# A change to a kernel

A Trainium2 kernel in raw Bass. Each change is traced through the code before it is run; then its result is given, and at the end why.

## The inputs

From the reference program:

~~~python
D_MODEL = 1024
BATCH = 1
SEQ = 2048
DEPTH = 1
DEC_BATCH = 1
DEC_SEQ = 64
PAST_LEN = 128
CHUNK = 64
ATTN_HEADS = 4
ATTN_HEAD_DIM = D_MODEL // 16
D_ATTN_QK = ATTN_HEADS * 2 * ATTN_HEAD_DIM
D_ATTN = ATTN_HEADS * 2 * ATTN_HEAD_DIM
REC_HEADS = 4
REC_KEY_DIM = D_MODEL // 8
REC_VAL_DIM = D_MODEL // 8
D_REC_K = REC_HEADS * REC_KEY_DIM
D_REC = REC_HEADS * REC_VAL_DIM
D_MIX = D_ATTN + D_REC
SPLIT_SIZES = (D_ATTN_QK, D_ATTN_QK, D_ATTN, D_ATTN, D_REC_K, D_REC_K, D_REC, D_REC)
PROJ_WIDTH = 2 * D_ATTN_QK + 2 * D_ATTN + 2 * D_REC_K + 2 * D_REC
Q_BLOCK = 128
EPS = 1e-6
ATTN_SCALE = ATTN_HEAD_DIM ** -0.5
kernel_name = 'hybrid_diffattn_hgrn2_streaming'
_drawn_inputs = setup_inputs
def setup_inputs(seed: int = 0) -> dict:
    key = jax.random.key(seed)
    ks = jax.random.split(key, 13)
    nrm = jax.random.normal
    f32 = jnp.float32
    return {
        'x_prompt': nrm(ks[0], (BATCH, SEQ, D_MODEL), f32),
        'x_sample': nrm(ks[1], (DEC_BATCH, DEC_SEQ, D_MODEL), f32),
        'cache_k': nrm(ks[2], (DEPTH, DEC_BATCH, PAST_LEN, ATTN_HEADS, 2 * ATTN_HEAD_DIM), f32),
        'cache_v': nrm(ks[3], (DEPTH, DEC_BATCH, PAST_LEN, ATTN_HEADS, 2 * ATTN_HEAD_DIM), f32),
        'state_h': 0.5 * nrm(ks[4], (DEPTH, DEC_BATCH, REC_HEADS, REC_KEY_DIM, REC_VAL_DIM), f32),
        'norm_g': 1.0 + 0.02 * nrm(ks[5], (DEPTH, D_MODEL), f32),
        'w_in': nrm(ks[6], (DEPTH, D_MODEL, PROJ_WIDTH), f32) * D_MODEL ** -0.5,
        'lambda_qk': 0.1 * nrm(ks[7], (DEPTH, 4, ATTN_HEAD_DIM), f32),
        'subln_g': 1.0 + 0.02 * nrm(ks[8], (DEPTH, 2 * ATTN_HEAD_DIM), f32),
        'rec_lb': 0.1 * nrm(ks[9], (DEPTH + 1, D_REC_K), f32),
        'rec_norm_g': 1.0 + 0.02 * nrm(ks[10], (DEPTH, REC_VAL_DIM), f32),
        'w_out': nrm(ks[11], (DEPTH, D_MIX, D_MODEL), f32) * D_MIX ** -0.5,
        'final_g': 1.0 + 0.02 * nrm(ks[12], (D_MODEL,), f32),
    }
def setup_inputs(seed=0):
    import zlib
    import numpy as np
    out = dict(_drawn_inputs(seed))
    spreads = {}
    factors = {}
    for name, (base, spread) in spreads.items():
        noise = np.random.default_rng([zlib.crc32(name.encode()), seed]).standard_normal(out[name].shape)
        drawn = base * np.exp(spread * noise) if base else spread * noise
        out[name] = jnp.asarray(drawn.astype(out[name].dtype))
    for name, factor in factors.items():
        out[name] = (out[name] * factor).astype(out[name].dtype)
    return out
~~~

## The kernel

This version passes the check below. Parts that the changes do not touch are left out, as marked.

~~~python
from contextlib import ExitStack
import numpy as np
import concourse.bass as bass
from concourse import mybir
P = 128
D_MODEL = 1024
SEQ = 2048
DEC = 64
PAST = 128
HEADS = 4
HD = 64
VD = 128
CHUNK = 64
KT = D_MODEL // P
PT = SEQ // P
NT = PT + 1
SAMPLE = NT - 1
SLOTS = NT + 1
CACHE_SLOT = PT
# ... lines 20 to 22 left out
NX = NS + 2
EPS = 1e-6
SCALE = HD ** -0.5
LAM_INIT = 0.2
MASKED = -1e30
# ... lines 28 to 34 left out
def chunks_of(t):
    k0, n = keys_of(t)
    return [(k0 + c, min(512, n - c), c) for c in range(0, n, 512)]
def blocks_of(t, c):
    k0, w, _ = chunks_of(t)[c]
    return [(b, (k0 + b) // P, min(P, w - b)) for b in range(0, w, P)]
def lo_of(kt):
    if kt in LO_POOL:
        return "w_lo_pool", LO_POOL.index(kt) + 1
    return "w_lo_vec", kt + 1 - sum(j < kt for j in LO_POOL)
NCH = sum(len(chunks_of(t)) for t in range(NT))
T_USES = NCH + 3 * NT
QK_USES = 2 * NCH + 2 * NT
XRING = 3
RAWRING = 4
LO_POOL = (3, 6)
LO_PER = dict(w_lo_vec=KT - len(LO_POOL), w_lo_pool=len(LO_POOL))
EVEN, ODD = (NT + 1) // 2, NT // 2
PAIRS = PT // 2
def build(nc, x_prompt, x_sample, cache_k, cache_v, state_h, norm_g, w_in, lambda_qk, subln_g, rec_lb,
          rec_norm_g, w_out, final_g, y_prompt, y_sample, new_k_prompt, new_v_prompt, new_h_prompt,
          new_k_sample, new_v_sample, new_h_sample):
    f32, f32r, i32 = mybir.dt.float32, mybir.dt.float32r, mybir.dt.int32
    ALU, ACT, AX = mybir.AluOpType, mybir.ActivationFunctionType, mybir.AxisListType
    ctx = ExitStack()
    with ctx:
# ... lines 61 to 68 left out
        xs = nc.dram_tensor("xs", [NT, P, 2 * KT * P], f32).ap()
        mix = nc.dram_tensor("mix", [NT, P, 2, HEADS, VD], f32).ap()
        w_hi = sb("w_hi", [P, KT, 1024], f32r)
        w_lo = sb("w_lo", [P, KT, 1024], f32r)
        w_raw = sb("w_raw", [P, RAWRING, 1024])
        xr = sb("xr", [P, XRING, 2, KT, P], f32r)
        kp = sb("kp", [P, 2, SLOTS * P], f32r)
        vv = sb("vv", [P, SLOTS, VD])
        scores = sb("scores", [P, 2, SEQ])
        bias = sb("bias", [P, SEQ])
        at = sb("at", [P, 2, 512])
# ... lines 80 to 92 left out
        dd = sb("dd", [P, NX, P])
        xx = sb("xx", [P, NX, P])
# ... lines 95 to 105 left out
        junk_rows = (at[:, :, :].rearrange("p a c -> p (a c)"),
                     dd[:, 0:8, :].rearrange("p a c -> p (a c)"))
        x_raw = (w_raw[:, 0, :], w_raw[:, 3, :])
        x_norm, x_gain = w_raw[:, 1, :], w_raw[:, 2, :]
        w_raw0 = ([scores[:, m, 1024 * a:1024 * a + 1024] for m in range(2) for a in range(2)]
                  + [vv[:, 8 * a:8 * a + 8, :].rearrange("p k c -> p (k c)") for a in range(2)]
                  + [bias[:, 1024 * a:1024 * a + 1024] for a in range(2)])
        def raw_piece(weights, kt):
            return w_raw0[kt] if isinstance(weights, int) and weights == 0 else w_raw[:, kt % RAWRING, :]
        gains = kq[:, :, :, :].rearrange("p a n c -> p (a n c)")[:, 0:D_MODEL]
        heads_in = bias[:, :].rearrange("p (a c) -> p a c", a=2)
        rows_in = scores[:, 1, :].rearrange("p (a c) -> p a c", a=2)
        xn = vv[:, 0:2 * KT, :].rearrange("p (a k) c -> p a (k c)", a=2)
        kc = sb("kc", [P, P])
# ... lines 120 to 126 stand in the diff
        lb = sb("lb", [P, HEADS])
        oml = sb("oml", [P, HEADS])
        lbh = sb("lbh", [P, 2])
        lam = sb("lam", [P, 6])
        half = sb("half", [P, 2])
        ssq = sb("ssq", [P, 2])
# ... lines 133 to 143 left out
        pab = ps("pab")
# ... lines 145 to 147 left out
        PER = dict(
            w_hi_ready=KT, w_freed=KT - 1, proj_b=NT, proj_done=NT, a_evac=NT, b_evac=NT, qk_split=NT,
            nat_b=NT, pb_free=NT, z_ready=NT, gates=NT, rect_t=NT, q_t=NT, k_t=NT,
            t_evac=T_USES, qk_done=2 * NCH, kscore_done=NT, qk_free=QK_USES, neg_max=NT, prob_ready=NT,
            combined=NCH, at_t=NCH, pv_done=NT, cum_ready=NT, dist_ready=NT, decay_ready=NT, k_decayed=NT,
            q_decayed=NT, kd_t=NT, kd_evac=NT, rec_acc=NT, rec_out=NT, sumsq=NT, rs_ready=NT, fin_done=NT,
# ... lines 154 to 156 left out
        PRIME = dict(qk_split=1, pb_free=1, fin_done=1, qk_free=2, t_evac=2, gates=1,
                     k_out0=16, k_out1=16, v_out=16, mix_out0=16, mix_out1=16, h_out=16,
                     fo_mm=2, fo_add=2, y_out0=16, y_out1=16)
        PRIMED_BY = dict(gpsimd=("gates", "k_out0", "k_out1", "v_out", "mix_out0", "mix_out1", "h_out",
                                 "y_out0", "y_out1"),
                         vector=("qk_split", "pb_free", "fin_done", "qk_free", "fo_add"),
                         scalar=("t_evac",), tensor=("fo_mm",))
        assert sorted(PRIME) == sorted(sum(PRIMED_BY.values(), ()))
        S = {name: ctx.enter_context(nc.semaphore(name)) for name in list(PER) + [
            "x_in0", "x_in1", "gains_in", "const_in", "raw_in0", "raw_in1", "raw_in2", "raw_in3", "raw_in4", "raw_in5", "raw_in6", "raw_in7", "xs_out0",
            "xs_out1", "xs_out2", "xr_in0", "xr_in1", "xr_in2", "y_out0", "y_out1", "mixin0", "mixin1", "rowsin0", "rowsin1",
            "x_sq", "x_rs", "x_rs_mean", "x_rows", "x_t", "x_hi", "x_lo", "fo_rs_mean",
            "masks_ready", "table_ready", "lam_dots", "lb_shifted", "setup_exp", "vec_setup", "pool_setup",
            "apart", "fo_t", "fo_hi", "fo_lo", "fo_mm", "fo_add", "fo_sq", "fo_rs", "fo_y"]}
        def need(eng, h, name, n):
            eng.wait_ge(S[name], h * PER[name] + (PRIME.get(name, 0) + n))
# ... lines 173 to 181 left out
        for t in range(NT + 1):
            if t > 0:
                for c in range(len(chunks_of(t - 1))):
                    for m in range(2):
                        qk_use["qk", t - 1, c, m] = len(qk_use)
                        qk_index[t - 1, c, m] = len(qk_index)
                for part in range(2):
                    qk_use["rec", t - 1, part] = len(qk_use)
            if t < NT:
                t_use["rec", t] = len(t_use)
            if t > 0:
                for c in range(len(chunks_of(t - 1))):
                    t_use["at", t - 1, c] = len(t_use)
# ... lines 195 to 205 left out
        def _(sp):
            def raw_load(weights, kt):
                place = raw_piece(weights, kt)
                if weights is None:
                    sp.dma_start(place, w_out[0, kt * P:(kt + 1) * P, :]).then_inc(S[f"raw_in{kt}"], 16)
                else:
                    rows = w_in[0, kt * P:(kt + 1) * P, :].rearrange("p (g h c) -> p g h c", g=8, h=HEADS)
# ... lines 213 to 223 left out
            def xs_store(t):
                sp.wait_ge(S["x_lo"], t + 1)
                sp.dma_start(xs[t], xr[:, t % XRING].rearrange("p a k c -> p (a k c)").bitcast(f32)
                             ).then_inc(S[f"xs_out{t % XRING}"], 16)
            def x_load(t):
                slot = t % XRING
                sp.dma_start(xr[:, slot].rearrange("p a k c -> p (a k c)").bitcast(f32), xs[t]
                             ).then_inc(S[f"xr_in{slot}"], 16)
# ... lines 232 to 236 left out
            for kt in range(2, KT):
                raw_load(0, kt)
            with nc.allow_non_contiguous_dma(reason="small constants"):
# ... lines 240 to 244 left out
                for r in range(2):
                    sp.dma_start(lbr[:, r, :], rec_lb[r].rearrange("(h d) -> d h", h=HEADS)
                                 ).then_inc(S["const_in"], 16)
            def mix_store(h, t):
                need(sp, h, "fin_done", t + 1)
# ... lines 250 to 255 left out
            def load_heads(i, par):
                if not (isinstance(i, int) and i == 0):
# ... lines 258 to 262 left out
            def head(h, last):
                def one_head(ap):
                    return ap[:, bass.ds(h, 1), :].rearrange("t o d -> t (o d)")
                first = isinstance(h, int) and h == 0
                following = None if last else h + 1
                def raw_ahead(kt):
                    name, n = lo_of(RAWRING + kt)
# ... lines 270 to 272 left out
                def ahead_load(h, done, t):
                    assert (done - 1) % XRING == t
                    if first:
                        sp.wait_ge(S[f"xs_out{t}"], 16 * XR_PER[t])
                    need(sp, h, "proj_done", done)
                    apart(sp)
                    x_load(t)
                for t in range(NT):
                    if first:
# ... lines 282 to 287 left out
                    elif 1 <= t and t + 2 < NT:
                        need(sp, h, "proj_done", t)
                        apart(sp)
                        x_load(t + 2)
                    if t == 1:
                        if first:
                            need(sp, h, "proj_done", 1)
# ... lines 295 to 298 left out
                    if t == (SAMPLE if first else 2):
                        if first:
# ... lines 301 to 303 left out
                    if not last and t >= NT - 2:
# ... lines 305 to 311 left out
                    if 0 < t < SAMPLE:
                        mix_store(h, t - 1)
                for kt in range(RAWRING, KT):
                    name, n = lo_of(kt - RAWRING)
# ... lines 316 to 318 left out
                if not last:
                    ahead_load(h, NT, 1)
                mix_store(h, SAMPLE - 1)
                if last:
# ... lines 323 to 330 left out
                mix_store(h, SAMPLE)
# ... lines 332 to 338 left out
            with sp.Fori(1, HEADS - 1) as h:
                head(h, False)
            head(HEADS - 1, True)
            need(sp, HEADS - 1, "mix_out0", 16 * EVEN)
# ... lines 343 to 375 left out
            need(sp, HEADS - 1, "k_out0", 16 * EVEN)
            apart(sp)
            need(sp, HEADS - 1, "k_out1", 16 * ODD)
            apart(sp)
        @block.tensor
        def _(pe):
            mm, tr = nc.tensor.matmul, nc.tensor.transpose
            pe.wait_ge(S["masks_ready"], 1)
            prime(pe, "tensor")
            def x_transposes(t):
                pe.wait_ge(S["x_rows"], t + 1)
                if t >= 2:
                    need(pe, 0, "t_evac", t_use["k", t - 2] + 1)
                if t > 0:
                    pe.wait_ge(S["x_lo"], t)
                for kt in range(KT):
                    last = tr(tb[:, kt // 4, P * (kt % 4):P * (kt % 4) + P], x_norm[:, P * kt:P * kt + P],
                              ident[:, :])
                last.then_inc(S["x_t"], 1)
            x_transposes(0)
            def project(h, t, first):
                units = qk_units(t - 1) if t > 0 else []
                slot = t % XRING
                if first:
                    pe.wait_ge(S["x_hi"], t + 1)
# ... lines 401 to 432 stand in the diff
                need(pe, h, "q_decayed", t + 1)
                for part, blocks in enumerate((range(1, 5), range(5, NS))):
                    u = qk_use["rec", t, part]
                    need(pe, h, "qk_free", u - 1)
                    for j, b in enumerate(blocks):
                        q = NS - 2 if b == 1 else b - 2
                        last = mm(qkb[:, u % 2, P * j:P * j + P], kl[:, b, :], ql[:, q, :], start=True, stop=True)
                last.then_inc(S["kscore_done"], 1)
                need(pe, h, "fin_done", t)
                apart(pe)
                tr(oar[0:n, 1, 256:384], kl[:, 0, 0:n], ident[:, :]).then_inc(S["kd_t"], 1)
            def rec_output(h, t):
# ... lines 445 to 449 left out
                if t == SAMPLE:
                    need(pe, h, "cache_in", 48)
                s_in = state if t < PT else state_s
                mm(oar[:, 1, 0:P], st[:, :], vr[:, t % 2, :], start=True, stop=False)
                mm(oar[:, 1, 0:P], ql[:, NS - 1, :], s_in[:, :], start=False, stop=True)
                mm(oar[:, 1, P:2 * P], kd[0:n, :], vr[0:n, t % 2, :], start=True, stop=True
                   ).then_inc(S["rec_out"], 1)
            def attend(h, t, first):
                if t == SAMPLE:
                    need(pe, h, "cache_in", 48)
                need(pe, h, "fin_done", t)
                chunks = chunks_of(t)
                if first and t + 2 < NT:
                    pe.wait_ge(S["x_lo"], t + 3)
                def transposes(c):
                    u = t_use["at", t, c]
# ... lines 466 to 469 left out
                    for b, _, n in blocks_of(t, c):
                        last = tr(tb[0:n, u % 2, b:b + P], scores[:, 0, chunks[c][2] + b:chunks[c][2] + b + n],
                                  ident[:, :])
                    last.then_inc(S["at_t"], 1)
                def values(c):
                    u = t_use["at", t, c]
                    need(pe, h, "t_evac", u + 1)
                    blocks = blocks_of(t, c)
                    for j, (b, slot, n) in enumerate(blocks):
                        last = mm(oar[:, 0, 0:VD], at[0:n, u % 2, b:b + P], vv[0:n, slot, :],
                                  start=(c == 0 and j == 0), stop=(c == len(chunks) - 1 and j == len(blocks) - 1))
                    return last
                transposes(0)
                for c in range(len(chunks)):
                    if c + 1 < len(chunks):
                        transposes(c + 1)
                    last = values(c)
                last.then_inc(S["pv_done"], 1)
            def transpose_recurrence(h, t, first):
                if first and t + 1 < NT:
                    pe.wait_ge(S["x_lo"], t + 2)
                u = t_use["rec", t]
                need(pe, h, "t_evac", u - 1)
                need(pe, h, "nat_b", t + 1)
                tr(tb[:, u % 2, 0:P], nb[:, 0, :], ident[:, :])
                tr(tb[:, u % 2, P:2 * P], rc[:, 1, :], ident[:, :])
                tr(tb[:, u % 2, 2 * P:3 * P], nb[:, 1, :], ident[:, :]).then_inc(S["rect_t"], 1)
            def transpose_qk(h, t):
                u = t_use["q", t]
                need(pe, h, "t_evac", u - 1)
                need(pe, h, "qk_split", t + 1)
                for j in range(4):
                    last = tr(tb[:, u % 2, P * j:P * j + P], qn[:, j, :].bitcast(f32), ident[:, :])
                last.then_inc(S["q_t"], 1)
                u = t_use["k", t]
                need(pe, h, "t_evac", u - 1)
                if t == SAMPLE:
                    need(pe, h, "cache_split", 1)
                    for j in range(4):
                        last = tr(tb[:, u % 2, P * j:P * j + P], qn[:, (6, 4, 7, 5)[j], :].bitcast(f32), ident[:, :])
                else:
                    for j in range(2):
                        last = tr(tb[:, u % 2, P * j:P * j + P], qn[:, 4 + j, :].bitcast(f32), ident[:, :])
                last.then_inc(S["k_t"], 1)
            def qk_units(t):
                return [(c, m) for c in range(len(chunks_of(t))) for m in range(2)]
            def qk(h, t, c, m):
                if c == 0:
                    need(pe, h, "t_evac", t_use["k", t] + 1)
                k0, w, _ = chunks_of(t)[c]
                u = qk_use["qk", t, c, m]
                need(pe, h, "qk_free", u - 1)
                for part in range(2):
                    last = mm(qkb[:, u % 2, 0:w], q2[:, m, part, :], kp[:, m, k0:k0 + w],
                              start=(part == 0), stop=(part == 1))
                last.then_inc(S["qk_done"], 1)
            def head(h, first):
                for t in range(NT + 1):
                    if t < NT:
                        project(h, t, first)
                    else:
                        for c, m in qk_units(t - 1):
                            qk(h, t - 1, c, m)
# ... lines 533 to 540 stand in the diff
                        transpose_qk(h, t)
            head(0, True)
            with pe.Fori(1, HEADS) as h:
# ... lines 544 to 552 stand in the diff
                              heads_in[:, par, P * kt:P * kt + P], ident[:, :])
                last.then_inc(S["fo_t"], 1)
            def epi_project(i, par):
                pe.wait_ge(S["fo_lo"], 2 * i + (par + 1))
                past(pe, "fo_add", 2 * i + (par - 1))
                bank = (pab, qkb)[par]
                for kt in range(KT):
                    for part in range(2):
                        x = xr[:, par, part, kt, :]
                        for w in ((w_hi, w_lo) if part == 0 else (w_hi,)):
                            for b in range(2):
                                last = mm(bank[:, b, :], x, w[:, kt, 512 * b:512 * b + 512],
# ... lines 565 to 571 stand in the diff
            need(pe, HEADS, "w_lo_vec", LO_PER["w_lo_vec"])
            need(pe, HEADS, "w_lo_pool", LO_PER["w_lo_pool"])
            epi_transposes(0, 0)
            with pe.Fori(0, PAIRS) as i:
                epi_transposes(i, 1)
                epi_project(i, 0)
# ... lines 578 to 581 left out
        def _(act):
            F = nc.scalar.activation
            prime(act, "scalar")
            nc.scalar.preload_act_table_set("natural_log_exp_and_others")
            def x_square(t):
# ... lines 587 to 589 left out
                F(x_norm, x_raw[t % 2], ACT.Square, accum_out=tsq[:, 0:1]).then_inc(S["x_sq"], 1)
            def x_high(t):
# ... lines 592 to 594 left out
                F(xr[:, t % XRING, 0], tb[:, :, :], ACT.Copy).then_inc(S["x_hi"], 1)
            def split_weights(h, pieces):
                first = isinstance(h, int) and h < 0
                for kt in pieces:
                    if not first:
                        if kt < KT - 1:
                            need(act, h, "w_freed", kt + 1)
                        else:
                            need(act, h, "proj_done", NT)
                    act.wait_ge(S[f"raw_in{kt}"], (h + 1) * 16 + 16)
                    F(w_hi[:, kt, :], raw_piece(h + 1, kt), ACT.Copy).then_inc(S["w_hi_ready"], 1)
            x_square(0)
            x_high(0)
            split_weights(-1, range(2))
            x_square(1)
            split_weights(-1, range(2, KT))
# ... lines 611 to 617 left out
                need(act, h, "kd_t", t + 1)
                F(kd[0:n, :], oar[0:n, 1, 256:384], ACT.Copy).then_inc(S["kd_evac"], 1)
            def attention_columns(h, t):
                need(act, h, "proj_done", t + 1)
                pa = pab[:, 0, :]
                q_out = qn[:, 0:4, :].rearrange("p (m a) (d e) -> p m a d e", m=2, d=2)[:, :, 0]
# ... lines 624 to 629 stand in the diff
                    need(act, h, "v_out", 0)
                F(vv[:, slot_of(t), :], pa[:, 2 * P:3 * P], ACT.Copy)
                F(zz[:, 0, :], pa[:, 3 * P:4 * P], ACT.Copy)
                F(ez[:, 0, :], pa[:, 3 * P:4 * P], ACT.Exp, scale=-1.0).then_inc(S["a_evac"], 1)
            def recurrence_columns(h, t):
                need(act, h, "proj_b", t + 1)
                pb = pab[:, 1, :]
                F(fb[:, :, :].rearrange("p g c -> p (g c)"), pb[:, 0:2 * P], ACT.Exp, scale=-1.0)
                F(vr[:, t % 2, :], pb[:, 2 * P:3 * P], ACT.Copy)
# ... lines 639 to 646 stand in the diff
                    w = P * len(blocks_of(t, c))
                    need(act, h, "at_t", at_index[t, c] + 1)
                    F(at[:, u % 2, 0:w], tb[:, u % 2, 0:w], ACT.Copy).then_inc(S["t_evac"], 1)
            def sum_squares(h, t):
                need(act, h, "rec_out", t + 1)
                need(act, h, "pv_done", t + 1)
                F(junk[:, 0:P], oar[:, 0, 0:P], ACT.Square, scale=rsum[:, 0:1], accum_out=ssq[:, 0:1])
                F(junk[:, P:2 * P], oar[:, 1, 0:P], ACT.Square, accum_out=ssq[:, 1:2]).then_inc(S["sumsq"], 1)
            def copy_recurrence(h, t):
                u = t_use["rec", t]
                need(act, h, "rect_t", t + 1)
                F(lf[:, :], tb[:, u % 2, P:2 * P], ACT.Ln, scale=lbh[:, 1:2], bias=lbh[:, 0:1])
                F(qt[:, :], tb[:, u % 2, 0:P], ACT.Copy)
                F(kt_[:, :], tb[:, u % 2, 2 * P:3 * P], ACT.Copy, scale=lbh[:, 1:2]).then_inc(S["t_evac"], 1)
            def copy_qk(h, t):
# ... lines 662 to 667 left out
                first, w = (slot_of(t) * P, P) if t < PT else (CACHE_SLOT * P, 2 * P)
                F(kp[:, :, first:first + w], tb[:, u % 2, 0:2 * w].rearrange("p (m c) -> p m c", m=2), ACT.Copy
                  ).then_inc(S["t_evac"], 1)
            def softmax_exp(h, t):
                n = keys_of(t)[1]
                need(act, h, "neg_max", t + 1)
                for m in range(2):
                    last = F(scores[:, m, 0:n], scores[:, m, 0:n], ACT.Exp, bias=nmx[:, m:m + 1], scale=SCALE,
                             accum_out=sums[:, m:m + 1])
                last.then_inc(S["prob_ready"], 1)
            def decay_exp(h, t):
# ... lines 679 to 682 left out
                F(xx[:, :, :], dd[:, :, :], ACT.Exp).then_inc(S["decay_ready"], 1)
            def head(h, first):
                for t in range(NT + 1):
# ... lines 686 to 689 left out
                    if first and t + 2 < NT:
                        x_square(t + 2)
                    if t > SAMPLE:
                        split_weights(h, range(4, 5))
                    if t > 0:
                        copy_decayed_keys(h, t - 1)
# ... lines 696 to 707 stand in the diff
                    if t < NT:
                        copy_qk(h, t)
                        decay_exp(h, t)
                    if first and t + 2 < NT:
                        x_high(t + 2)
            head(0, True)
            with act.Fori(1, HEADS) as h:
                head(h, False)
            def epi_hi(i, par):
                act.wait_ge(S["fo_t"], 2 * i + (par + 1))
                past(act, "fo_mm", 2 * i + (par - 1))
                F(xr[:, par, 0], tb[:, :, :], ACT.Copy).then_inc(S["fo_hi"], 1)
# ... lines 720 to 731 left out
        def _(dve):
            v = nc.vector
            tt, stt, ts = v.tensor_tensor, v.scalar_tensor_tensor, v.tensor_scalar
            prime(dve, "vector")
            setup = [0]
            def setup_link(ins):
                setup[0] += 1
                ins.then_inc(S["vec_setup"], 1)
                dve.wait_ge(S["vec_setup"], setup[0])
            def x_normalise(t):
                dve.wait_ge(S["x_rs"], t + 1)
                stt(x_norm, x_raw[t % 2], trs[:, 0:1], x_gain, ALU.mult, ALU.mult).then_inc(S["x_rows"], 1)
            def x_low(t):
                dve.wait_ge(S["x_hi"], t + 1)
                tt(xr[:, t % XRING, 1].rearrange("p k c -> p (k c)"), tb[:, :, :].rearrange("p b c -> p (b c)"),
                   xr[:, t % XRING, 0].rearrange("p k c -> p (k c)").bitcast(f32), ALU.subtract
                   ).then_inc(S["x_lo"], 1)
            def split_weights(h, pieces):
                for kt in pieces:
                    if kt not in LO_POOL:
                        need(dve, h + 1, "w_hi_ready", kt + 1)
                        tt(w_lo[:, kt, :], raw_piece(h + 1, kt), w_hi[:, kt, :].bitcast(f32), ALU.subtract
                           ).then_inc(S["w_lo_vec"], 1)
# ... lines 755 to 757 left out
            x_low(0)
            split_weights(-1, range(3))
            x_normalise(1)
            split_weights(-1, range(3, KT))
            dve.wait_ge(S["const_in"], 80)
            for j in range(2):
                v.tensor_tensor_reduce(out=nb[:, j, 0:HD], in0=lamv[:, 2 * j, :], in1=lamv[:, 2 * j + 1, :], scale=1.0,
                                       scalar=0.0, op0=ALU.mult, op1=ALU.add, accum_out=lam[:, j:j + 1]
                                       ).then_inc(S["lam_dots"], 1)
            setup_link(tt(lb[:, :], lbr[:, 0, :], lbr[:, 1, :], ALU.max))
            for r in range(2):
                tt(lbw[:, r, :], lbr[:, r, :], lb[:, :], ALU.subtract).then_inc(S["lb_shifted"], 1)
            dve.wait_ge(S["setup_exp"], 2)
            setup_link(tt(lam[:, 4:5], lam[:, 3:4], lam[:, 2:3], ALU.subtract))
            setup_link(v.tensor_scalar_add(lam[:, 5:6], lam[:, 4:5], -LAM_INIT))
            setup_link(tt(lb[:, :], lbw[:, 2, :], lbw[:, 3, :], ALU.add))
            setup_link(v.reciprocal(oml[:, :], lb[:, :]))
# ... lines 775 to 793 stand in the diff
                need(dve, h, "h_out", 0)
                v.memset(state[:, :], 0.0)
                v.tensor_copy(lbh[:, 0:1], lb[:, bass.ds(h, 1)])
                v.tensor_copy(lbh[:, 1:2], oml[:, bass.ds(h, 1)]).then_inc(S["head_set"], 1)
            def sum_scores(h, t):
                need(dve, h, "kscore_done", t + 1)
                for part, (a, b) in enumerate(((0, 4), (4, NS - 1))):
                    u = qk_use["rec", t, part]
                    tt(masked[:, a:b, :], qkb[:, u % 2, 0:P * (b - a)].rearrange("p (l c) -> p l c", c=P),
                       causal[:, a:b, :], ALU.mult).then_inc(S["qk_free"], 1)
# ... lines 804 to 806 left out
            def attention_columns(h, t):
                need(dve, h, "a_evac", t + 1)
                pa = pab[:, 0, :]
                q_blocks = qn[:, 0:4, :].rearrange("p (m a) (d e) -> p m a d e", m=2, d=2)
                q_in = pa[:, 0:P].rearrange("p (m e) -> p m e", m=2).unsqueeze(2).to_broadcast([P, 2, 2, HD])
                tt(q_blocks[:, :, 1], q_in, q_blocks[:, :, 0].bitcast(f32), ALU.subtract)
                tt(qn[:, 4:6, HD:P], pa[:, P:2 * P].rearrange("p (m e) -> p m e", m=2),
                   qn[:, 4:6, 0:HD].bitcast(f32), ALU.subtract).then_inc(S["qk_split"], 1)
                if t == SAMPLE:
                    need(dve, h, "cache_in", 48)
                    k_in = kc[:, :].rearrange("p (m e) -> p m e", m=2)
                    link(h, v.tensor_copy(qn[:, 6:8, 0:HD], k_in))
                    tt(qn[:, 6:8, HD:P], k_in, qn[:, 6:8, 0:HD].bitcast(f32), ALU.subtract
                       ).then_inc(S["cache_split"], 1)
            def recurrence_columns(h, t):
# ... lines 822 to 825 left out
                tt(nb[:, 0, :], pab[:, 1, 0:P], rc[:, 0, :], ALU.mult).then_inc(S["pb_free"], 1)
                stt(nb[:, 1, :], fb[:, 1, :], FMAX, rc[:, 1, :], ALU.min, ALU.mult).then_inc(S["nat_b"], 1)
# ... lines 828 to 830 left out
            def finish(h, t):
# ... lines 832 to 834 left out
                stt(mx[:, t % 2, 0, :], oar[:, 0, 0:P], rsa[:, 0:1], gate[:, t % 2, 0, :], ALU.mult, ALU.mult)
                s = state if t < PT else state_s
                stt(s[:, :], s[:, :], total[:, t % 2:t % 2 + 1], oar[:, 1, P:2 * P], ALU.mult, ALU.add)
                stt(mx[:, t % 2, 1, :], oar[:, 1, 0:P], rs[:, 1:2], gate[:, t % 2, 1, :], ALU.mult, ALU.mult
                    ).then_inc(S["fin_done"], 1)
            def accumulate_decay(h, t):
                need(dve, h, "t_evac", t_use["rec", t] + 1)
                v.tensor_tensor_scan(dd[:, NX - 1, :], ones[:, :], lf[:, :], 0.0, ALU.mult, ALU.add
                                     ).then_inc(S["cum_ready"], 1)
            def biased_scores(h, t):
                chunks = chunks_of(t)
                zero = SEQ - P - P * (t if t < PT else 1)
                for c, (_, w, off) in enumerate(chunks):
                    for m in range(2):
                        u = qk_use["qk", t, c, m]
# ... lines 850 to 853 left out
                        v.tensor_tensor_reduce(
                            out=scores[:, m, off:off + w], in0=qkb[:, u % 2, 0:w],
                            in1=bias[:, zero + off:zero + off + w], scale=1.0,
                            scalar=(mxs[:, m, c - 1:c] if c else -3e38), op0=ALU.add, op1=ALU.max,
                            accum_out=mxs[:, m, c:c + 1]).then_inc(S["qk_free"], 1)
                    if c == 0 and len(chunks) > 1 and t > 0:
# ... lines 860 to 863 left out
                ts(nmx[:, :], mxs[:, :, len(chunks) - 1], -SCALE, None, ALU.mult).then_inc(S["neg_max"], 1)
                if len(chunks) == 1:
# ... lines 866 to 868 left out
            def combine(h, t):
                need(dve, h, "prob_ready", t + 1)
                link(h, v.reciprocal(rsum[:, :], sums[:, :]))
                link(h, stt(cneg[:, :], sums[:, 0:1], rsum[:, 1:2], lam[:, 5:6], ALU.mult, ALU.mult))
                for _, w, off in chunks_of(t):
                    stt(scores[:, 0, off:off + w], scores[:, 1, off:off + w], cneg[:, 0:1], scores[:, 0, off:off + w],
                        ALU.mult, ALU.add).then_inc(S["combined"], 1)
            def apply_decay(h, t):
                at_last = P - 1 if t < PT else DEC - 1
                need(dve, h, "decay_ready", t + 1)
                v.tensor_copy(total[:, t % 2:t % 2 + 1], xx[:, NX - 1, at_last:at_last + 1])
                tt(kl[:, :, :], kt_[:, :].unsqueeze(1).to_broadcast([P, NS, P]), xx[:, 0:NS, :], ALU.mult
                   ).then_inc(S["k_decayed"], 1)
            def head(h, first):
                chain[0] = 0
                head_start(h)
                for t in range(NT + 1):
                    if t == NT:
                        combine(h, t - 1)
                    if t > SAMPLE:
                        split_weights(h, range(4, 5))
                    if t < NT:
                        recurrence_columns(h, t)
                    if t > 0:
# ... lines 893 to 904 stand in the diff
                        biased_scores(h, t)
                    else:
                        finish(h, t - 1)
                    if first and t + 2 < NT:
                        x_low(t + 2)
            head(0, True)
            with dve.Fori(1, HEADS) as h:
                head(h, False)
            assert chain[0] == PER["vec_chain"], chain[0]
            def epi_lo(i, par):
                dve.wait_ge(S["fo_hi"], 2 * i + (par + 1))
                tt(xr[:, par, 1].rearrange("p k c -> p (k c)"), tb[:, :, :].rearrange("p b c -> p (b c)"),
                   xr[:, par, 0].rearrange("p k c -> p (k c)").bitcast(f32), ALU.subtract
                   ).then_inc(S["fo_lo"], 1)
            def epi_add(i, par):
                dve.wait_ge(S[f"rowsin{par}"], 16 * i + 16)
                apart(dve)
                dve.wait_ge(S["fo_mm"], 2 * i + (par + 1 + PRIME["fo_mm"]))
                rows = rows_in[:, par, :]
                tt(rows, (pab, qkb)[par][:, :, :].rearrange("p b c -> p (b c)"), rows, ALU.add
                   ).then_inc(S["fo_add"], 1)
            def epi_normalise(i, par):
                dve.wait_ge(S["fo_rs"], 2 * i + (par + 1))
# ... lines 928 to 935 stand in the diff
                epi_normalise(i, 0)
                epi_lo(i + 1, 0)
                epi_add(i, 1)
                epi_normalise(i, 1)
            epi_add(PAIRS, 0)
            epi_normalise(PAIRS, 0)
        @block.gpsimd
        def _(pool):
# ... lines 944 to 946 left out
            def setup_link(ins):
                setup[0] += 1
                ins.then_inc(S["pool_setup"], 1)
                pool.wait_ge(S["pool_setup"], setup[0])
            g.memset(half[:, :], -0.5)
            g.memset(ident[:, :], 0.0)
            setup_link(g.memset(causal[:, :, :], 1.0))
            g.affine_select(out=ident[:, :], in_=ident[:, :], compare_op=ALU.not_equal, fill=1.0, base=0,
                            pattern=[[-1, P]], channel_multiplier=1).then_inc(S["masks_ready"], 1)
            def row_scale(ready, signal, n, par):
                pool.wait_ge(S[ready], n)
                apart(pool)
                g.tensor_scalar(tms[:, par:par + 1], tsq[:, par:par + 1], 1.0 / D_MODEL, EPS, ALU.mult, ALU.add
                                ).then_inc(S[signal + "_mean"], 1)
                pool.wait_ge(S[signal + "_mean"], n)
                g.tensor_tensor(trs[:, par:par + 1], tms[:, par:par + 1], half[:, 0:1], ALU.pow
                                ).then_inc(S[signal], 1)
            def split_weights(h, pieces):
                for kt in pieces:
                    need(pool, h + 1, "w_hi_ready", kt + 1)
# ... lines 967 to 977 stand in the diff
            for j, size in enumerate((BASE,) + tuple(2 * s for s in HALVES)):
                nblk = P // size
                out = causal[:, j, :].rearrange("p (b r) -> p b r", b=nblk)
                setup_link(keep(out, [[-size, nblk], [0, size]], 0, 1))
                if j == 0:
                    setup_link(keep(out, [[size, nblk], [1, size]], 0, -1))
                else:
                    setup_link(keep(out, [[size, nblk], [0, size]], size // 2 - 1, -1))
                    setup_link(keep(out, [[0, nblk], [1, size]], -(size // 2), 0))
# ... lines 987 to 991 left out
            def gates(h, t):
                need(pool, h, "z_ready", t + 1)
                link(h, g.tensor_tensor(zz[:, :, :], zz[:, :, :], ez[:, :, :], ALU.mult))
                g.tensor_tensor(gate[:, t % 2, :, :], zz[:, :, :], gains2[:, :, :], ALU.mult).then_inc(S["gates"], 1)
            def apply_decay(h, t):
                need(pool, h, "decay_ready", t + 1)
                g.tensor_tensor(ql[:, :, :], qt[:, :].unsqueeze(1).to_broadcast([P, NS, P]), xx[:, NX - NS:NX, :],
                                ALU.mult).then_inc(S["q_decayed"], 1)
            def head_scales(h, t):
                need(pool, h, "sumsq", t + 1)
                apart(pool)
                link(h, g.tensor_scalar(ms[:, :], ssq[:, :], 1.0 / VD, EPS, ALU.mult, ALU.add))
                link(h, g.tensor_tensor(rs[:, :], ms[:, :], half[:, :], ALU.pow))
                g.tensor_tensor(rsa[:, :], rs[:, 0:1], rsum[:, 0:1], ALU.mult).then_inc(S["rs_ready"], 1)
            def exponents(h, t):
                n = P if t < PT else DEC
                need(pool, h, "cum_ready", t + 1)
                cum = dd[:, NX - 1, :]
                sub = ALU.subtract
                for j, s in enumerate(HALVES):
                    c = cum.rearrange("p (b a r) -> p b a r", a=2, r=s)
                    o = dd[:, 2 + j, :].rearrange("p (b a r) -> p b a r", a=2, r=s)
# ... lines 1014 to 1018 left out
                g.tensor_tensor(dd[:, 1, :].rearrange("p (b r) -> p b r", r=BASE), ref, c, sub)
                g.tensor_tensor(dd[:, NX - 2, :].rearrange("p (b r) -> p b r", r=BASE), c, ref, sub)
                g.tensor_tensor(dd[:, 0, 0:n], cum[:, n - 1:n].to_broadcast([P, n]), cum[:, 0:n], sub
                                ).then_inc(S["dist_ready"], 1)
            def head(h, first):
                chain[0] = 0
                for t in range(NT + 1):
                    if first and t + 2 < NT:
                        row_scale("x_sq", "x_rs", t + 3, 0)
                    if t < NT:
                        exponents(h, t)
                    if t >= SAMPLE:
                        split_weights(h, LO_POOL[:1] if t == SAMPLE else LO_POOL[1:])
# ... lines 1032 to 1037 left out
            with pool.Fori(1, HEADS) as h:
                head(h, False)
            assert chain[0] == PER["pool_chain"]
            with pool.Fori(0, PAIRS) as i:
                for par in range(2):
                    row_scale("fo_sq", "fo_rs", 2 * i + (par + 1), par)
            row_scale("fo_sq", "fo_rs", NT, 0)
_INS = ["x_prompt", "x_sample", "cache_k", "cache_v", "state_h", "norm_g", "w_in", "lambda_qk", "subln_g", "rec_lb",
        "rec_norm_g", "w_out", "final_g"]
_OUTS = [(1, SEQ, D_MODEL), (1, DEC, D_MODEL), (1, 1, SEQ, HEADS, 2 * HD), (1, 1, SEQ, HEADS, VD),
         (1, 1, HEADS, VD, VD), (1, 1, DEC, HEADS, 2 * HD), (1, 1, DEC, HEADS, VD), (1, 1, HEADS, VD, VD)]
# ... lines 1049 to 1062 left out
~~~

## The check

Each version is built for the chip and then run in the instruction-level simulator with its race detector on. The run must end, and the outputs must be finite and agree with the reference within bounds. A version can fail by a data race, a semaphore race, a deadlock, NaN or inf, wrong values, a read of memory that it has not written, or a refusal by the build. The simulator fills memory that was never written with NaN and refuses most reads of bytes that still belong to an earlier tile.

## Change 1, to the kernel above

~~~diff
--- before.py
+++ after.py
@@ -120,7 +120,7 @@
         ident = sb("ident", [P, P])
         ones = sb("ones", [P, P])
         gains2 = sb("gains2", [P, 2, P])
-        tables = [a[:, 0:8, :].rearrange("p a c -> p (a c)").bitcast(i32) for a in (xx, dd)]
+        tables = (at[:, :, :].rearrange("p a c -> p (a c)").bitcast(i32), scores[:, 1, 1024:2048].bitcast(i32))
         lamv = masked[:, 0:2, :].rearrange("p a (b d) -> p (a b) d", b=2)
         lbr = sb("lbr", [P, 2, HEADS])
         lbw = sb("lbw", [P, 4, HEADS])
@@ -401,32 +401,42 @@
                     pe.wait_ge(S["x_lo"], t + 1)
                 else:
                     pe.wait_ge(S[f"xr_in{slot}"], (h - 1) * (16 * XR_PER[slot]) + 16 * (t // XRING + 1))
-                for b in (1, 0):
-                    need(pe, h, ("qk_split", "pb_free")[b], t)
-                    for kt in range(KT):
-                        if b == 0 and kt == 2 and t > 0:
-                            rec_scores(h, t - 1)
-                        if t == 0 and b == 1:
-                            name, n = lo_of(kt)
-                            need(pe, h, "w_hi_ready", kt + 1)
-                            need(pe, h, name, n)
-                        for part in range(2):
-                            x = xr[:, slot, part, kt, :]
-                            for w in ((w_hi, w_lo) if part == 0 else (w_hi,)):
-                                last = mm(pab[:, b, :], x, w[:, kt, 512 * b:512 * b + 512],
-                                          start=(kt == 0 and part == 0 and w is w_hi),
-                                          stop=(kt == KT - 1 and part == 1))
-                        if t == SAMPLE and b == 0 and kt < KT - 1:
-                            last.then_inc(S["w_freed"], 1)
-                        if b == 1 and kt >= 1:
-                            if first and kt == (2 if t > 0 else KT - 1) and t < NT - 1:
-                                x_transposes(t + 1)
-                            for c, m in units[kt - 1:kt]:
-                                qk(h, t - 1, c, m)
-                        if b == 0 and kt == 0:
-                            for c, m in units[KT - 1:]:
-                                qk(h, t - 1, c, m)
-                    last.then_inc(S[("proj_done", "proj_b")[b]], 1)
+                steps = [(b, kt) for b in (1, 0) for kt in range(KT)]
+                if t == 0:
+                    steps = [(b, kt) for kt in range(KT) for b in (1, 0)]
+                for b, kt in steps:
+                    if kt == 0:
+                        need(pe, h, ("qk_split", "pb_free")[b], t)
+                    if b == 0 and kt == 6 and t > 0:
+                        transpose_recurrence(h, t, first)
+                    if b == 0 and kt == 2 and t > 0:
+                        rec_scores(h, t - 1)
+                    if t == 0 and b == 1:
+                        name, n = lo_of(kt)
+                        need(pe, h, "w_hi_ready", kt + 1)
+                        need(pe, h, name, n)
+                    for part in range(2):
+                        x = xr[:, slot, part, kt, :]
+                        for w in ((w_hi, w_lo) if part == 0 else (w_hi,)):
+                            last = mm(pab[:, b, :], x, w[:, kt, 512 * b:512 * b + 512],
+                                      start=(kt == 0 and part == 0 and w is w_hi),
+                                      stop=(kt == KT - 1 and part == 1))
+                    if t == SAMPLE and b == 0 and kt < KT - 1:
+                        last.then_inc(S["w_freed"], 1)
+                    if b == 1 and kt >= 1:
+                        if first and kt == 2 and 0 < t < NT - 1:
+                            x_transposes(t + 1)
+                        for c, m in units[kt - 1:kt]:
+                            qk(h, t - 1, c, m)
+                    if b == 0 and kt == 0:
+                        for c, m in units[KT - 1:]:
+                            qk(h, t - 1, c, m)
+                    if kt == KT - 1:
+                        last.then_inc(S[("proj_done", "proj_b")[b]], 1)
+                        if first and t == 0 and b == 0:
+                            x_transposes(1)
+                if t == 0:
+                    transpose_recurrence(h, t, first)
             def rec_scores(h, t):
                 n = P if t < PT else DEC
                 need(pe, h, "k_decayed", t + 1)
@@ -533,8 +543,6 @@
                         rec_scores(h, t - 1)
                     if t > 0:
                         rec_output(h, t - 1)
-                    if t < NT:
-                        transpose_recurrence(h, t, first)
                     if t > 0:
                         attend(h, t - 1, first)
                     if t < NT:
@@ -544,9 +552,7 @@
                 head(h, False)
             def epi_transposes(i, par):
                 pe.wait_ge(S[f"mixin{par}"], 16 * i + 16)
-                if isinstance(i, int) and i == 0 and par == 0:
-                    pass
-                else:
+                if not (isinstance(i, int) and i == 0 and par == 0):
                     pe.wait_ge(S["fo_lo"], 2 * i + par)
                 for kt in range(KT):
                     last = tr(tb[:, kt // 4, P * (kt % 4):P * (kt % 4) + P],
@@ -565,7 +571,6 @@
                                           start=(kt == 0 and part == 0 and w is w_hi),
                                           stop=(kt == KT - 1 and part == 1))
                 last.then_inc(S["fo_mm"], 1)
-            need(pe, HEADS - 1, "fin_done", NT)
             need(pe, HEADS - 1, "t_evac", T_USES)
             need(pe, HEADS - 1, "qk_free", QK_USES)
             need(pe, HEADS, "w_hi_ready", KT)
@@ -624,6 +629,8 @@
                 q_in = pa[:, 0:P].rearrange("p (m e) -> p m e", m=2).unsqueeze(2).to_broadcast([P, 2, 2, HD])
                 F(q_out, q_in, ACT.Copy)
                 F(qn[:, 4:6, 0:HD], pa[:, P:2 * P].rearrange("p (m e) -> p m e", m=2), ACT.Copy)
+                if t > 0:
+                    copy_weights(h, t - 1, (0,))
                 need(act, h, f"k_out{t % 2}", 16 * (t // 2))
                 F(kn[:, t % 2, :], pa[:, P:2 * P], ACT.Copy)
                 if t == 0:
@@ -639,8 +646,8 @@
                 need(act, h, "gates", t)
                 F(zz[:, 1, :], pb[:, 3 * P:4 * P], ACT.Copy)
                 F(ez[:, 1, :], pb[:, 3 * P:4 * P], ACT.Exp, scale=-1.0).then_inc(S["b_evac"], 1)
-            def copy_weights(h, t):
-                for c in range(len(chunks_of(t))):
+            def copy_weights(h, t, chunks):
+                for c in chunks:
                     if t == SAMPLE - 1:
                         split_weights(h, (c,))
                     u = t_use["at", t, c]
@@ -696,12 +703,12 @@
                     if t > SAMPLE:
                         split_weights(h, range(5, 6))
                     if t < NT:
-                        attention_columns(h, t)
                         if t == 0:
                             need(act, h, "head_set", 1)
                         copy_recurrence(h, t)
+                        attention_columns(h, t)
                     if t > 0:
-                        copy_weights(h, t - 1)
+                        copy_weights(h, t - 1, range(int(t < NT), len(chunks_of(t - 1))))
                         if t > SAMPLE:
                             split_weights(h, range(6, KT))
                         sum_squares(h, t - 1)
@@ -775,19 +782,19 @@
             setup_link(tt(lb[:, :], lbw[:, 2, :], oml[:, :], ALU.mult))
             setup_link(tt(oml[:, :], lbw[:, 3, :], oml[:, :], ALU.mult))
             setup_link(ts(gains2[:, 0, :], gains2[:, 0, :], 1.0 - LAM_INIT, None, ALU.mult))
-            x_low(1)
-            dve.wait_ge(S["w_lo_pool"], len(LO_POOL))
-            for part in range(2):
-                dve.wait_ge(S["table_ready"], part + 1)
-                last = v.tensor_copy(bias[:, 1024 * part:1024 * part + 1024], tables[part])
-            setup_link(last)
-            setup_link(stt(bias[:, :], bias[:, :], -1.0, bias[:, :], ALU.mult, ALU.min))
-            v.memset(bias[0:CHUNK, SEQ - CHUNK:SEQ], MASKED).then_inc(S["vec_setup"], 1)
             chain = [0]
             def link(h, ins):
                 chain[0] += 1
                 ins.then_inc(S["vec_chain"], 1)
                 need(dve, h, "vec_chain", chain[0])
+            def make_bias():
+                dve.wait_ge(S["w_lo_pool"], len(LO_POOL))
+                for part in range(2):
+                    dve.wait_ge(S["table_ready"], part + 1)
+                    last = v.tensor_copy(bias[:, 1024 * part:1024 * part + 1024], tables[part])
+                setup_link(last)
+                setup_link(stt(bias[:, :], bias[:, :], -1.0, bias[:, :], ALU.mult, ALU.min))
+                setup_link(v.memset(bias[0:CHUNK, SEQ - CHUNK:SEQ], MASKED))
             def head_start(h):
                 if not (isinstance(h, int) and h == 0):
                     ts(bias[:, :], bias[:, :], 0.25, None, ALU.mult)
@@ -893,12 +900,17 @@
                         sum_scores(h, t - 1)
                     if 0 < t < NT:
                         combine(h, t - 1)
+                    if first and t == 0:
+                        x_low(1)
+                    if t < NT:
+                        accumulate_decay(h, t)
                     if first and t + 2 < NT:
                         x_normalise(t + 2)
                     if t < NT:
                         attention_columns(h, t)
-                        accumulate_decay(h, t)
                         gate_sigmoids(h, t)
+                    if first and t == 0:
+                        make_bias()
                     if t >= SAMPLE:
                         split_weights(h, range(4) if t == SAMPLE else range(5, KT))
                     if t < NT:
@@ -928,8 +940,8 @@
                 past(dve, f"y_out{par}", 16 * i)
                 stt(xn[:, par, :], rows_in[:, par, :], trs[:, par:par + 1], gains[:, :],
                     ALU.mult, ALU.mult).then_inc(S["fo_y"], 1)
+            epi_lo(0, 0)
             dve.wait_ge(S["gains_in"], 32)
-            epi_lo(0, 0)
             with dve.Fori(0, PAIRS) as i:
                 epi_lo(i, 1)
                 epi_add(i, 0)
@@ -967,11 +979,12 @@
                     g.tensor_tensor(w_lo[:, kt, :], raw_piece(h + 1, kt), w_hi[:, kt, :].bitcast(f32), ALU.subtract
                                     ).then_inc(S["w_lo_pool"], 1)
             row_scale("x_sq", "x_rs", 1, 0)
+            row_scale("x_sq", "x_rs", 2, 0)
+            split_weights(-1, LO_POOL)
+            pool.wait_ge(S["w_lo_pool"], len(LO_POOL))
             for part in range(2):
                 g.iota(tables[part], pattern=[[-2, 1024]], base=2 * (SEQ - P - 1024 * part),
                        channel_multiplier=2).then_inc(S["table_ready"], 1)
-            row_scale("x_sq", "x_rs", 2, 0)
-            split_weights(-1, LO_POOL)
             def keep(out, pattern, base, step):
                 return g.affine_select(out=out, in_=out, compare_op=ALU.is_ge, fill=0.0, base=base,
                                        pattern=pattern, channel_multiplier=step)
~~~

### Trace

1. Hunks in order.
- `tables` moves from `xx`/`dd` to `at` and `scores[:, 1, 1024:2048]`.
- `project` walks a `steps` list: kt-major at t == 0, `x_transposes(1)` after the last step, and `transpose_recurrence` at b=0, kt=6 (t>0) or after the loop (t=0).
- `transpose_recurrence` leaves the head loop. `epi_transposes` gets a reworded condition. The final PE wait on `fin_done` goes.
- Act: chunk 0 of `copy_weights` runs inside `attention_columns`, and `copy_recurrence` runs before it.
- Vector: `x_low(1)` and the bias build move into head 0, t=0. `accumulate_decay` precedes `attention_columns`. `epi_lo(0, 0)` precedes the `gains_in` wait.
- Pool: `row_scale` 2 and the split come before the iotas, with a new wait on `w_lo_pool`.

2. Do the new tables overwrite live bytes? `w_raw0[3]` is `scores[:, 1, 1024:2048]`, which is exactly tables[1]. Its readers are Act's `w_hi` copy (w_hi_ready 4) and Pool's subtraction (3 is in `LO_POOL`). Pool waited for w_hi_ready 7 for piece 6, then `pool.wait_ge(S["w_lo_pool"], len(LO_POOL))`. Both reads are finished. Vector skips piece 3.

3. tables[0] is `at`, 2*512 words, 1024 as needed. The first head write to it is Act's copy after at_t(0,0), which needs `combined` from Vector's loop t=1. `make_bias` read the table in Vector's loop t=0. The in-order Vector queue plus that chain orders them. `junk_rows` has no printed use during setup.

4. The bias destination overlays pieces 6 and 7. Act's reads are covered by w_hi_ready 8, which Vector took for its own piece 7. Pool's read of 6 is covered by the w_lo_pool wait in `make_bias`. The two copies, the `stt` and the memset are linked, and `biased_scores(0)` comes after them in Vector's loop.

5. PSUM at t=0. The steps are (1,0),(0,0),(1,1),... Bank pab[:,1] starts at (1,0) and pab[:,0] at (0,0). These are separate 2 KiB banks, so one group's start flag cannot clear the other's written-bits, as the Trainium skill's PSUM page describes. The weight waits sit at b==1, which precedes b==0 of the same kt. `proj_b` is raised at (1,7) and `proj_done` at (0,7), once each. `w_freed` still fires seven times, at SAMPLE, b=0.

6. Can start-up lock? PE needs w_lo 1..8 for project(0). Vector issues its six in setup and Pool its two before the iotas, neither needing project. PE then runs x_transposes(1) on x_rows 2 and x_lo 1, both from setup. `transpose_recurrence(0)` waits for x_lo 2 and nat_b 1. Vector's loop t=0 does `recurrence_columns` (b_evac 1, fed by proj_b 1), then `x_low(1)` on x_hi 2. Act's `x_high(1)` must lie in lines 611 to 617, which are left out; the head starts at x_high(2). It needs x_t 2, now available. Act then reaches `copy_recurrence(0)`, and Vector's `accumulate_decay` gets t_evac. `x_normalise(2)` needs x_rs 3, from Pool's head loop after Act's x_square(2), and Act issues that before copy_recurrence. No cycle.

7. Is anyone waiting for a total of `vec_setup` that is now late? The memset still adds exactly one, now with a self wait. Pool lines 987 to 991 are left out; a wait there for the full count would block x_rs 3. No printed line has such a wait, and `gates` gets `gains2` through z_ready.

8. Middle trip t=5, first head. x_transposes(6) at b=1, kt=2 uses both tb halves after k(4) is evacuated and x_lo 5. Then rec(5) waits for x_lo 7, t_evac through use u-2, and nat_b 6. x_lo 7 is x_low(6), at the end of Vector's loop 4; it needs x_t 7, already issued. nat_b 6 needs `biased_scores(4)` done: its two units are issued at b=1. For t=16 there are eight units, the last issued at b=0, kt=0, still ahead of kt=6. b_evac 6 comes from Act before it waits for kd_t 5, issued at kt=2. No cycle.

9. Does the earlier `copy_recurrence(t)` overwrite operands? `lf` and `kt_` are read by Vector's accumulate_decay(t-1) and apply_decay(t-1), whose `k_decayed` rec_scores(t-1) awaits. `qt` is read by Pool; `need(pe, h, "q_decayed", t + 1)` in rec_scores precedes the transpose that raises rect_t. All three are safe. `nb` is rewritten only after later projections, hence after this transpose; PE matmuls complete in order.

10. The earlier accumulate_decay(t) writes `dd[:, NX-1]`. Its readers are Pool's exponents(t-1) and Act's decay_exp(t-1). The path k_decayed (after decay_ready) → rec_scores(t-1) → rect_t → t_evac orders them. At t=0 of a later head the previous head's t==NT rec_scores serves. Who fills `ones` is in unprinted lines.

11. t_evac order: uses run rec t, at t-1 chunks, q, k. Act now gives rec, chunk 0, then `range(int(t < NT), ...)`. At t=NT the range starts at 0. No use is doubled or skipped. Chunk 0's at_t needs combine(t-1), which precedes Vector's a_evac wait, so the copy placed before a_evac does not block itself. fin_done for attend comes from work before loop t's a_evac wait. At t=16, split_weights(h,(0,)) follows proj_done 17, so w_freed 1 has been met.

12. The at slot: chunk c's transpose follows values(c-2) on PE, so Act's write after at_t is ordered after that read.

13. Removed `fin_done` wait: the epilogue writes tb, pab and qkb, not oar. tb is covered by t_evac T_USES and qkb by QK_USES. pab is covered by transpose_qk's qk_split and by nat_b, which follows pb_free. `epi_lo(0,0)` reads only tb and xr, no gains. The reworded condition is equivalent.

14. Weighing: no fault is found in the printed lines. The riskiest new access is the iota over `scores[:, 1, 1024:2048]`, closed by `pool.wait_ge(S["w_lo_pool"], len(LO_POOL))`. What remains is the hidden users of `vec_setup` and `ones`. The forecast is that the version passes.

Verdict before the run: it passes the check (chance of passing: 83 in 100).

### Result

The version passed the check.

## Why change 1 passed

A near version failed with a data race:

~~~text
RaceCondition: Single-core race (core 0)
WRITE(scores) without proper synchronization with prior op READ(scores) which is Pool instruction #14, but this WRITE is only synchronized with Pool instructions through #12.
Prior Instruction I-11093 :  PL TensorTensor wait:S[w_hi_ready]>=4 out=[dt.float32r@w_lo_set+3072:[[8192, 128], [1, 1024]]] in=[dt.float32@scores_set+3072:[[4096, 128], [1, 1024]], dt.float32@w_hi_set+3072:[[8192, 128], [1, 1024]]] op=AluOpType.subtract  update:S[w_lo_pool]++1
Current Instruction I-11097 :  PL Iota out=[dt.int32@scores_set+3072:[[4096, 128], [1, 1024]]] pattern=[[-2, 1024]] base=1792 channel_multiplier=2  update:S[table_ready]++1
~~~

From that version to this one:

~~~diff
--- before.py
+++ after.py
@@ -795,5 +795,5 @@
                 setup_link(last)
                 setup_link(stt(bias[:, :], bias[:, :], -1.0, bias[:, :], ALU.mult, ALU.min))
-                v.memset(bias[0:CHUNK, SEQ - CHUNK:SEQ], MASKED).then_inc(S["vec_setup"], 1)
+                setup_link(v.memset(bias[0:CHUNK, SEQ - CHUNK:SEQ], MASKED))
             def head_start(h):
                 if not (isinstance(h, int) and h == 0):
@@ -982,4 +982,5 @@
             row_scale("x_sq", "x_rs", 2, 0)
             split_weights(-1, LO_POOL)
+            pool.wait_ge(S["w_lo_pool"], len(LO_POOL))
             for part in range(2):
                 g.iota(tables[part], pattern=[[-2, 1024]], base=2 * (SEQ - P - 1024 * part),
~~~

The easiest place to break is the new home of the second table. `tables[1]` is `scores[:, 1, 1024:2048]`, the same bytes as `w_raw0[3]`, and 3 is in `LO_POOL`. Pool therefore reads those bytes in `split_weights(-1, LO_POOL)` and then overwrites them with `g.iota`.

The near version had no wait between the two. Its message names exactly that pair: TensorTensor I-11093 reads scores+3072 for piece 3, and Iota I-11097 writes it, "only synchronized with Pool instructions through #12" while the read is #14. The rule comes from the message, for conflicting Pool instructions such as these two: the checker wants the earlier one's completion covered, by a wait or an explicit drain, even inside one queue. `pool.wait_ge(S["w_lo_pool"], len(LO_POOL))` waits for both Pool subtractions. Act's read of piece 3 is covered by Pool's wait for w_hi_ready 7 before piece 6.

The old tables lay in `xx` and `dd`, which hold no weight piece, so the old order needed no such wait.

The other differing line links the memset of `bias`. It now runs in head 0 close to `biased_scores(0)`, which reads those bytes. Without the link a second report is likely; not run, because the message stops at the first pair.

Moving `make_bias` also keeps `w_raw0[6]` safe through its own w_lo_pool wait.

On a chip. No chip run of this version is shown, and a pass in the simulator leaves that open.

The trace in hindsight. The forecast was right. Step 2 decided it, by finding the overlap with `w_raw0[3]` and the Pool wait that closes it; step 4 gave the linked memset.

Step 8 is false in "after k(4) is evacuated and x_lo 5": `x_transposes(6)` runs `pe.wait_ge(S["x_lo"], t)` with t = 6, so it waits for x_lo 6, the signal of x_low(5). The conclusion stands, since `project(5)` already waits for x_lo 6. Step 8 also miscounts in "its two units are issued at b=1": tile 4 has 640 keys (its bias slice starts at zero = 1408 and ends at `SEQ`), which makes two chunks and four units, since `qk_units` gives two units per chunk. All four are issued at b=1, after kt 1 to 4, so the order holds.

Step 6 placed `x_high(1)` in left-out lines. Step 8's order of b_evac 6 before the kd_t wait, step 7's absence of a full-count `vec_setup` wait and step 10's `ones` also rest on left-out lines. The pass shows that none of them fails in the simulator.

To carry over. When a setup table moves onto bytes that also stage an input piece, list every engine that reads the piece and check for a wait on each reader's completion before the new write, even when reader and writer share the Pool queue.
